# A change to a kernel

A Trainium2 kernel in raw Bass. Each change is traced through the code before it is run; then its result is given, and at the end why.

## The inputs

From the reference program:

~~~python
D_MODEL = 1024
BATCH = 1
SEQ = 512
DEPTH = 2
N_MIXERS = 2
N_POOL_LAYERS = (DEPTH + N_MIXERS - 1) // N_MIXERS
N_MLA_LAYERS = DEPTH // N_MIXERS
EXPAND = 2
POOL_WIDTH = EXPAND * D_MODEL
POOL_WINDOWS = (2, 4, 8, 16)
N_POOL_GROUPS = len(POOL_WINDOWS)
POOL_GROUP = POOL_WIDTH // N_POOL_GROUPS
N_HEADS = 16
QK_NOPE_DIM = 128
QK_ROPE_DIM = 64
QK_HEAD_DIM = QK_NOPE_DIM + QK_ROPE_DIM
V_HEAD_DIM = 128
Q_LORA_RANK = 384
KV_LORA_RANK = 256
MLA_WIDTH = N_HEADS * V_HEAD_DIM
MLA_IN_WIDTH = Q_LORA_RANK + KV_LORA_RANK + QK_ROPE_DIM + MLA_WIDTH
ROPE_THETA = 10000.0
Q_BLOCK = 128
EPS = 1e-6
DEPTH_2 = 1
ATT_PATTERNS = ((128, 1), (512, 4), (2048, 16))
ATT_GROUPS = len(ATT_PATTERNS)
ATT_HEADS = 8
ATT_HEAD_DIM = 64
ATT_WIDTH = ATT_HEADS * ATT_HEAD_DIM
ATT_BLOCK = 128
RWKV_WIDTH = D_MODEL
RWKV_HEAD_DIM = 64
RWKV_HEADS = RWKV_WIDTH // RWKV_HEAD_DIM
DECAY_LORA = 64
AAA_LORA = 64
GATE_LORA = 160
D_FF = 2816
CONV_WIDTH = 3
N_BRANCHES = 2
RMS_EPS = 1e-6
def setup_inputs(seed=0):
    out = dict(first_inputs(seed))
    for name, value in second_inputs(seed + 1).items():
        if name != "x":
            out[name + "_2"] = value
    return out
def setup_inputs(seed=0):
    import zlib
    import numpy as np
    out = dict(_drawn_inputs(seed))
    spreads = {}
    factors = {'pool_norm': 3.812,
     'pool_scale': 6.007,
     'mla_norm': 8.0,
     'mla_q_norm': 8.0,
     'mla_kv_norm': 8.0,
     'b_ada_2': 2.833,
     'norm1_w_2': 6.232,
     'b_gate_2': 8.0,
     'w2_2': 173.986,
     'a0_2': 8.0,
     'k_k_2': 200.0,
     'k_a_2': 8.0,
     'lnx_w_2': 200.0,
     'lnx_b_2': 200.0,
     'norm2_w_2': 29.568,
     'conv_b_2': 64.0,
     'w0_2': 7.651,
     'w_att_out_2': 2.76}
    for name, (base, spread) in spreads.items():
        noise = np.random.default_rng([zlib.crc32(name.encode()), seed]).standard_normal(out[name].shape)
        drawn = base * np.exp(spread * noise) if base else spread * noise
        out[name] = __import__('jax').numpy.asarray(drawn.astype(out[name].dtype))
    for name, factor in factors.items():
        out[name] = (out[name] * factor).astype(out[name].dtype)
    return out
~~~

## The kernel

This version passes the check below. Parts that the changes do not touch are left out, as marked.

~~~python
from contextlib import ExitStack, nullcontext
import numpy as np
import concourse.bass as bass
from concourse import mybir
P = 128
S = 512
D = 1024
DT = D // P
EPS = 1e-6
POOL_WINDOWS = (2, 4, 8, 16)
PAD = 16
HEADS = 16
# ... lines 13 to 23 left out
PAIRS = D // P
# ... lines 25 to 28 left out
FT = D_FF // P
# ... lines 30 to 56 left out
STRIP0 = {}
for _name, _n, _m in STREAM:
    STRIP0[_name] = sum(n * m for _, n, m in STREAM[:len(STRIP0)])
# ... lines 60 to 85 left out
HEAD_STRIPS = [("q", 0), ("kv", 0)]
# ... lines 87 to 111 left out
        before = sum(2 if k % m != 1 else 1 for k in range(n + 1) if (k - n) % 2 == 0)
        return (STRIP0[ph] // 2 + before) * 16
    before = STRIP0[ph] // 2 + j // 2 + 1
# ... lines 115 to 130 left out
def att_rows(blocks):
    rows = []
# ... lines 133 to 150 left out
GRAM_TAKEN = {name: n + 1 for n, name in enumerate(("D", "DA", "U", "E16", "E32", "ak", "qb", "qk"))}
GRAM_MADE = {name: n + 1 for n, name in enumerate(("D", "A", "ak", "qb", "qk"))}
def levels_taken(k):
    return sum(len(level) for level in LEVELS[:k])
def level_made(w, k):
    return sum(len(level) > w for level in LEVELS[:k]) + 1
TAKEN_ALL = levels_taken(len(LEVELS))
MADE_ALL = [sum(len(level) > w for level in LEVELS) for w in range(2)]
HEAD_ROWS = (slice(0, CH), slice(CH, P))
# ... lines 160 to 167 stand in the diff
def build(nc, a, out):
    with ExitStack() as ctx:
        def sb(name, shape, dt=F32, stack=None):
            return (stack or ctx).enter_context(nc.sbuf_tensor(name, shape, dt))
        sems = {}
        def sem(name):
            if name not in sems:
                sems[name] = ctx.enter_context(nc.semaphore(name))
            return sems[name]
        bank = [ctx.enter_context(nc.psum_tensor(f"bank{b}", [P, S], F32)) for b in range(8)]
        scratch = nc.dram_tensor("stat_scratch", [4, S * ATT_HEADS], F32, kind="Internal").ap()
        x_kept = nc.dram_tensor("x_kept", [P, DT * S], F32, kind="Internal").ap()
        gates_kept = nc.dram_tensor("gates_kept", [PAIRS, 2, P, S], F32, kind="Internal").ap()
# ... lines 181 to 186 left out
        xT = sb("xT", [P, DT * S])
# ... lines 188 to 213 left out
        def tile(buf, i):
            return buf[:, i * S:(i + 1) * S]
# ... lines 216 to 259 left out
        with ExitStack() as st:
# ... lines 261 to 275 left out
            with ExitStack() as st2:
                yr = sb("yr", [P, PAIRS * S], F32, st2)
                with ExitStack() as st3:
                    wlow = sb("wlow", [P, S], F32, st3)
                    glow = sb("glow", [P, 2 * S], F32, st3)
# ... lines 281 to 284 left out
                    pcol = [sb(f"pcol{b}", [P, 16], F32, st3) for b in range(3)]
# ... lines 286 to 288 left out
                    vT = [sb(f"vT{b}", [P, S], F32, st3) for b in range(2)]
# ... lines 290 to 303 left out
                    Rr = sb("Rr", [P, S], F32, st3)
                    Kr = sb("Kr", [P, S], F32, st3)
# ... lines 306 to 329 left out
        V, A, G, M = nc.vector, nc.scalar, nc.gpsimd, nc.tensor
        products_done, raw_split = sem("products_done"), sem("raw_split")
        raw_loaded = [sem(f"raw_loaded{b}") for b in range(2)]
        evac = [sem(f"bank_taken{b}") for b in range(4)]
# ... lines 334 to 336 left out
        fill = lambda ph, b: FILL0[ph][b]
# ... lines 338 to 345 left out
        def gate_dst(p, j):
            return bank[GATE_BANK[min(p, 2)][j]]
# ... lines 348 to 373 left out
        def strip_source(ph, i, j):
# ... lines 375 to 384 left out
            if ph in ("mz", "heads"):
                kind, pair = ("z", j) if ph == "mz" else HEAD_STRIPS[j]
# ... lines 387 to 414 left out
        for name, rows in VEC_ROWS:
            full = a[name]
            if name == "mu_shift_2":
                vec_dmas.append((VEC0[name] + 26, 1, 32, full[0:1, 26 * P:RWKV_IN]))
                full, rows = full[:, 0:26 * P], 26
# ... lines 420 to 465 left out
                    sp.dma_start(x_kept, xT[:, :]).then_inc(sem("x_kept"), 16)
# ... lines 467 to 487 left out
        def _(pool):
# ... lines 489 to 542 left out
            def split_strips(ph, n, m, i):
                    for j in range(m):
                        s = STRIP0[ph] + i * m + j
                        par = s % 2 if ph == "rkv" else j % 2
                        _, K, W = strip_source(ph, i, j)
# ... lines 548 to 642 left out
        def add_squares(dve, name, d, which=None):
# ... lines 644 to 646 left out
            add = V.tensor_tensor(acc, acc, x, ALU.add) if d else V.tensor_copy(acc, x)
# ... lines 648 to 679 left out
        h_out = [(hH[d], hL[d]) for d in range(DT)]
# ... lines 681 to 684 left out
        def _(pe):
            def strip_ready(s, half):
                pe.wait_ge(raw_split, split_value(s, half))
            def product(dst, slot, W, c0, cw, acts, first=True, last=True, half_at=None, strip=None, ready=None):
                n = len(acts)
                for k in range(n):
                    if strip is not None and k in (0, first_half(n)):
                        strip_ready(strip, int(k > 0))
                    if ready is not None:
                        pe.wait_ge(ready[0], ready[1] + k)
                    wh = whi[slot][:, k * W + c0:k * W + c0 + cw]
                    wl = wlo[slot][:, k * W + c0:k * W + c0 + cw]
                    M.matmul(dst, wh, acts[k][0], start=(first and k == 0), stop=False)
                    M.matmul(dst, wh, acts[k][1], start=False, stop=False)
                    mm = M.matmul(dst, wl, acts[k][0], start=False, stop=(last and k == n - 1))
                    if half_at is not None and k + 1 == half_at:
                        mm.then_inc(products_done, 1)
                return mm
            def bank_free(ph, b, n):
                if isinstance(n, int) and fill(ph, b) + n == 0:
                    return
                pe.wait_ge(evac[b], fill(ph, b) + n)
# ... lines 707 to 749 left out
            def out_product(ph, acts, ready):
                with pe.Fori(0, 2) as i:
                    for nn in range(2):
                        for half in range(2):
                            pe.wait_ge(ready, half * 8 + 8)
                            s = STRIP0[ph] + i * 4 + nn * 2 + half
                            for j in range(2):
# ... lines 757 to 759 left out
                                product(bank[b][:, :], half, 256, j * P, P, acts[half * 8:half * 8 + 8],
                                        first=(half == 0), last=(half == 1), strip=s if j == 0 else None)\
# ... lines 762 to 808 left out
            def take_bank(name, i):
                b, n = HEAD_USE[name, i]
                if n > 0:
                    pe.wait_ge(evac[b], n)
# ... lines 813 to 817 left out
            def z_slice(i, n):
# ... lines 819 to 825 left out
                if k == DT - 1:
                    mm.then_inc(products_done, 1)
            def q_slice(i, n):
# ... lines 829 to 836 left out
                if n in (5, 8):
                    mm.then_inc(products_done, 1)
            def k_slice(i, n):
# ... lines 840 to 849 left out
                if n == 3:
                    mm.then_inc(products_done, 1)
            def v_slice(i, n):
# ... lines 853 to 862 left out
                if n == 7:
                    mm.then_inc(products_done, 1)
            def out_slice(g, n):
# ... lines 866 to 874 left out
                if k == 7:
                    mm.then_inc(products_done, 1)
# ... lines 877 to 892 left out
            def attention(i):
# ... lines 894 to 927 left out
                pe.wait_ge(evac[HEAD_USE["k0", i][0]], HEAD_USE["k0", i][1] + 1)
                pe.wait_ge(evac[HEAD_USE["k1", i][0]], HEAD_USE["k1", i][1] + 1)
# ... lines 930 to 980 left out
            with pe.Fori(0, 2) as i:
                for nn in range(2):
                    two_tiles("mla_out", STRIP0["mla_out"] + i * 2 + nn, nn, i,
# ... lines 984 to 986 left out
            units_before = 0
            for g in range(3):
                sg = STRIP0["att"] + g * 6
                if g == 0:
# ... lines 991 to 998 stand in the diff
                    if U >= 4:
                        pe.wait_ge(sem("att.exp"), U - 2)
                    blocks = units[u][1]
                    base = (units[u][0] // 2) * S
                    for n, (qb, kb0, nk, c0) in enumerate(att_rows(blocks)):
                        for h in range(2):
                            rows = slice(h * 64, h * 64 + 64)
                            M.matmul(bank[score_slot(U + h)][:, c0:c0 + nk * P],
                                     aq[rows, base + qb * P:base + (qb + 1) * P],
                                     ak[rows, base + kb0 * P:base + (kb0 + nk) * P],
                                     start=(n == 0), stop=False, skip_group_check=True)
                    for h in range(2):
# ... lines 1011 to 1024 left out
                        mm.then_inc(sem("att.s"), 1)
                for j in range(2):
                    if j == 1:
                        scores(0)
                    for blk in range(4):
# ... lines 1030 to 1040 left out
                        if blk % 2 == 1:
                            mm.then_inc(products_done, 1)
                def values_taken(banks):
                    for b in banks:
                        pe.wait_ge(evac[b], fill("att", b) + 3 * g + 3)
                def turned(u):
                    U = units_before + u
                    pe.wait_ge(sem("att.exp"), U + 1)
                    if U >= 1:
                        pe.wait_ge(sem("att.te"), U)
# ... lines 1051 to 1053 left out
                    mm.then_inc(sem("att.t"), 1)
                def values(t):
                    u, blocks = 2 * t, units[2 * t][1]
                    pair = units[u][0] // 2
                    first = u == 0 or units[u - 1][0] // 2 != pair
                    pe.wait_ge(sem("att.te"), units_before + u + 2)
                    if first and 4 * g + pair > 0:
                        pe.wait_ge(sem("att.num"), 4 * g + pair)
                    for n, (qb, kb) in enumerate(blocks):
                        for c in range(2):
                            v0 = kb * S + (2 * pair + c) * 64
                            mm = M.matmul(bank[7][c * 64:c * 64 + 64, qb * P:(qb + 1) * P], av[:, v0:v0 + 64],
                                          apT[(units_before + u + c) % 4][:, n * P:(n + 1) * P],
                                          start=(first and n == 0), stop=True, skip_group_check=True)
# ... lines 1068 to 1089 stand in the diff
                    if 2 * t + 4 < len(units):
                        scores(2 * t + 4)
# ... lines 1092 to 1099 stand in the diff
                part, i = divmod(n, 3)
                turn, k = divmod(part, DT)
                j = GATE_ORDER[min(p, 1)][turn]
                s, odd, dst = STRIP0["rkv"] + p * 3 + 2, p % 2, gate_dst(p, j)
                if i == 0 and turn == 0 and k in (0, first_half(DT)):
                    strip_ready(s, int(k > 0))
                wh, wl = [w[odd][:, k * 256 + j * P:k * 256 + (j + 1) * P] for w in (whi, wlo)]
                mm = M.matmul(dst[:, :], wl if i == 2 else wh, h_out[k][int(i == 1)],
                              start=(k == 0 and i == 0), stop=(k == DT - 1 and i == 2))
                if k == DT - 1 and i == 2:
                    mm.then_inc(products_done, 1)
            def rkv_slice(p, odd, n):
# ... lines 1112 to 1123 left out
                if k == DT - 1 or (z == 2 and k == 0):
                    mm.then_inc(products_done, 1)
# ... lines 1126 to 1134 left out
            def lora_products(q):
                pe.wait_ge(sem("lw.ld"), (q + 1) * 32)
                if q == 0:
                    pe.wait_ge(sem("lora.act"), 1)
                    pe.wait_ge(evac[3], fill("lora", 3) + 1)
                    pe.wait_ge(sem("att.num"), 12)
                else:
                    pe.wait_ge(sem("rk.sig"), q)
                if q == 1:
                    pe.wait_ge(sem("cmb.used"), 4)
                    pe.wait_ge(sem("gt.taken"), 1)
                M.matmul(lora_bank(q)[:, :], lw2[0:64, :], wlow[0:64, :], start=True, stop=True)
                M.matmul(bank[7][:, :], lw2[64:128, :], wlow[64:128, :], start=True, stop=True)\
                    .then_inc(sem("rk.lora"), 1)
# ... lines 1149 to 1156 left out
            def bonus_sums(q):
                pe.wait_ge(sem("rk.bon"), q + 1)
                if q >= 2:
                    pe.wait_ge(sem("gt.taken"), 2 * q + 2)
                M.matmul(bank[6][:, :], same[64][:, :], Rr[:, :], start=True, stop=True)\
                    .then_inc(sem("rk.bs"), 1)
# ... lines 1163 to 1173 left out
            def wide_part(q):
                def rkv(lo, hi):
                    for n in range(lo, hi):
                        rkv_slice(q, q % 2, n)
                lora_products(q)
                rkv(0, 2)
                if q >= 2:
                    variances(q - 2)
                rkv(2, 8)
                if q >= 2:
                    pe.wait_ge(sem("inv.dve"), q * TAKEN_ALL)
                    bonus_sums(q - 1)
                else:
                    pe.wait_ge(sem("gt.taken"), 2)
                rkv(8, 16)
                if q >= 2:
                    key_norms(q)
# ... lines 1191 to 1199 stand in the diff
                for n in range(3 * DT):
                    gate_part(q, n)
                pe.wait_ge(sem("rk.bonus"), q)
                pe.wait_ge(sem("rk.y"), q)
                for n in range(3 * DT, 6 * DT):
                    gate_part(q, n)
            def mix_part(kind, i, half, k, n):
                K, dst = (4 if kind == "a" else PAIRS), bank[MIX_BANK[kind][i % 2][half]]
                if n == 0 and k == 0:
                    if i >= 2:
                        pe.wait_ge(sem("mx.att_taken" if kind == "a" else "mx.r_taken"), 2 * (i - 2) + half + 1)
                    elif (kind, i, half) == ("r", 0, 1):
# ... lines 1212 to 1230 left out
                if k == K - 1 and n == 1:
                    mm.then_inc(products_done, 1)
                if k == K - 1 and n == 2:
                    mm.then_inc(sem("mx.att" if kind == "a" else "mx.rr"), 1)
# ... lines 1235 to 1261 left out
            def gram(q, name):
                b, left, right = {"D": (1, bT, aT[q % 2]), "A": (0, aT[q % 2], bT), "ak": (7, kkT, aT[q % 2]),
                                  "qb": (0, bT, rT[q % 2]), "qk": (7, kkT, rT[q % 2])}[name]
                if name == "D":
                    pe.wait_ge(sem("rk.kr"), q + 1)
                    pe.wait_ge(evac[1], fill("rkv", 1) + min(q + 1 + (q == 0), PAIRS))
                elif name == "A":
                    pe.wait_ge(sem("gt.taken"), 2 * q + 2)
                    pe.wait_ge(evac[0], fill("rkv", 0) + min(q + 1 + (q == 0), PAIRS))
# ... lines 1271 to 1277 left out
            def turn(b, x, signal, by=identity):
# ... lines 1279 to 1292 left out
                               identity if right == "I" else inv_t[right]).then_inc(sem(f"inv.pe{w}"), 1)
# ... lines 1294 to 1341 left out
            def chain(p):
# ... lines 1343 to 1356 left out
                pe.wait_ge(evac[2], fill("rkv", 2) + min(p + 2, PAIRS))
# ... lines 1358 to 1362 left out
                else:
                    pe.wait_ge(sem("gt.taken"), 4)
# ... lines 1365 to 1461 left out
            for u in range(4):
                i, nn = divmod(u, 2)
                for kk_ in range(3):
# ... lines 1465 to 1467 left out
                    for j in range(2):
# ... lines 1469 to 1471 left out
                        product(bank[b][:, :], j6 % 2, 256, j * P, P, acts, first=(kk_ == 0),
                                last=(kk_ == 2), strip=STRIP0["down"] + i * 6 + j6 if j == 0 else None,
                                ready=(sem("up.lo"), UP_CREDIT + k0 + 1) if u == 0 and j == 0 else None)\
                            .then_inc(products_done, 1)
# ... lines 1476 to 1486 left out
        def _(act):
# ... lines 1488 to 1493 left out
            def product_ready(s, half):
                act.wait_ge(products_done, done_value(s, half))
# ... lines 1496 to 1506 left out
            for g in range(4):
                s0 = STRIP0["pool"] + 6 * g
                for t in range(4):
# ... lines 1510 to 1513 left out
                    A.copy(upad[n % 2][:, PAD:PAD + S], bank[t][:, :]).then_inc(evac[t], 1)
                for t in range(4):
                    if g >= 1:
                        act.wait_ge(evac[t], 3 * g)
                    product_ready(s0 + 2 + t // 2, t % 2)
                    A.activation(tile(zp, t), bank[t][:, :], ACT.Silu).then_inc(evac[t], 1)
            act_norm(act, "n_mla", xt, D, lambda e, d: e.wait_ge(*out_tile_taken("pool_out", d)), h_out)
# ... lines 1521 to 1524 left out
            for t, (s, half, b) in enumerate(((0, 0, 0), (0, 1, 1), (1, 0, 2), (1, 1, 3), (2, 1, 0))):
                product_ready(s0 + s, half)
                A.copy(lat_t[t], bank[b][:, :]).then_inc(evac[b], 1)
            act.wait_ge(sem("trig.r"), 1)
            A.activation(sinT[:, :], tile(ang, 0), ACT.Sin).then_inc(sem("trig.s"), 1)
            A.activation(tile(ang, 1), tile(ang, 0), ACT.Sin, scale=0.5).then_inc(sem("trig.s"), 1)
# ... lines 1531 to 1533 left out
            def take_z(i, j):
                for half in range(2):
                    product_ready(STRIP0["mz"] + i * 2 + j, half)
                    A.activation(dtile(zm, i * 4 + j * 2 + half), bank[j * 2 + half][:, :], ACT.Silu)\
                        .then_inc(evac[j * 2 + half], 1)
# ... lines 1539 to 1545 left out
            def take_queries(i):
                head_products("q", i, 0)
                for h in range(2):
                    b = HEAD_USE[f"q{h}", i][0]
                    A.copy(tile(qT, h), bank[b][:, :]).then_inc(evac[b], 1)
            def take_keys(i):
                head_products("kv", i, 0)
                for h in range(2):
                    b = HEAD_USE[f"k{h}", i][0]
                    A.activation(tile(kT, h), bank[b][:, :], ACT.Copy, scale=QK_SCALE).then_inc(evac[b], 1)
            def take_values(i):
# ... lines 1557 to 1559 left out
                for n, name in enumerate(("va", "vb")):
                    b = HEAD_USE[name, i][0]
                    A.copy(vN[:, n * 512:(n + 1) * 512], bank[b][:, :]).then_inc(evac[b], 1)
            def take_condition(i):
                b = HEAD_USE["ada", i][0]
                act.wait_ge(sem("ada.col"), i + 1)
                A.copy(ada[:, i * 6:(i + 1) * 6], bank[b][:, 0:6]).then_inc(evac[b], 1)
            def upper_part(t):
                act.wait_ge(sem("m.y"), t // 2 * 4 + 4)
                A.copy(y2H[:, t * S:(t + 1) * S], tile(zm, t)).then_inc(sem("m.hi"), 1)
            def attention(i):
# ... lines 1571 to 1577 left out
                def take_turned(u):
# ... lines 1579 to 1582 left out
                    A.copy(probT[u % 2][:, 0:w], turn_bank[:, 0:w]).then_inc(sem("m.te"), 1)
# ... lines 1584 to 1649 left out
            act_upper(act, "n_1", h_out, [ada[:, d:d + 1] for d in range(DT)])
            act.wait_ge(sem("norm.lo"), NORM0["n_1"]["lo"] + DT)
            units_before = 0
            for g in range(3):
                sg = STRIP0["att"] + g * 6
# ... lines 1655 to 1665 stand in the diff
                    U = units_before + u
                    act.wait_ge(sem("att.max"), U + 1)
                    if U >= 2:
                        act.wait_ge(sem("att.t"), U - 1)
                    for qb, kb0, nk, c0 in att_rows(blocks):
# ... lines 1671 to 1673 left out
                    ex.then_inc(sem("att.exp"), 1)
                exponentials(0)
                exponentials(1)
                for b in range(4):
                    product_ready(sg + 5, b // 2)
                    A.copy(tile(av, b), bank[b][:, :]).then_inc(evac[b], 1)
                def take_pair(u):
                    h = units[u][0]
                    act.wait_ge(sem("att.pv"), units_before + u + 1)
                    A.copy(tile(num[g], h // 2), bank[7][:, :]).then_inc(sem("att.num"), 1)
# ... lines 1684 to 1691 left out
            act.wait_ge(sem("att.exp"), units_before)
            act.wait_ge(sem("att.max"), units_before)
# ... lines 1694 to 1712 left out
            act.wait_ge(sem("att.pv"), units_before)
            for dst, src in lora_loads(0):
                act.dma_start(dst, src).then_inc(sem("lw.ld"), 16)
            def load_lora(p):
                for dst, src in lora_loads(p):
                    act.dma_start(dst, src).then_inc(sem("lw.ld"), 16)
            def sigmoids(q):
                act.wait_ge(sem("rk.lora"), q + 1)
                if q > 0:
                    act.wait_ge(sem("rk.kr"), q)
                pc = pcol[q % 3]
                act.wait_ge(sem("rk.pc"), q + 1)
                A.activation(lwd[:, :], lora_bank(q)[:, :], ACT.Sigmoid, bias=pc[:, 3:4])
                A.activation(aa[:, :], bank[7][:, :], ACT.Sigmoid, bias=pc[:, 4:5]).then_inc(sem("rk.sig"), 1)
            for pr in range(4):
                if pr >= 1:
                    act.wait_ge(sem("cmb.pe"), pr)
                for g in range(3):
                    f = (fac0 if g == 0 else fac[:, 32 * g:32 * g + 32])[:, :]
                    f = f.rearrange("p (k h) -> p k h", k=4)[:, :, 2 * pr:2 * pr + 2]
# ... lines 1733 to 1742 stand in the diff
                if pr == 2:
                    sigmoids(0)
                    load_lora(1)
            def load_gate(p):
                act.wait_ge(sem("rk.g"), p + 1)
# ... lines 1748 to 1750 left out
            def load_mix_gates(i):
                if i == 0:
                    act.wait_ge(sem("gt.kept"), 16 * 2)
                    act.wait_ge(sem("rk.kr"), PAIRS)
                    act.wait_ge(sem("inv.dve"), PAIRS * TAKEN_ALL)
                else:
                    act.wait_ge(sem("gt.kept"), 16 * (2 * i + 2))
# ... lines 1758 to 1768 left out
            def key_squares(q):
                act.wait_ge(sem("rk.kk"), q + 1)
                A.activation(tile(sq, 0), kk[:, :], ACT.Square).then_inc(sem("rk.sq"), 1)
            def key_lengths(q):
                act.wait_ge(sem("rk.ss"), q + 1)
                A.activation(tile(sq, 1), bank[3][:, :], ACT.Sqrt).then_inc(sem("rk.nr"), 1)
            def decays(q):
                act.wait_ge(sem("rk.lp"), q + 1)
                A.activation(epos[:, :], cc[:, :], ACT.Exp)
                A.activation(fade[q % 2][:, 0:CHUNKS - 1], fade[q % 2][:, 0:CHUNKS - 1], ACT.Exp)
                A.activation(lwd[:, :], lwd[:, :], ACT.Exp)
                act.drain()
                A.activation(cc[:, :], cc[:, :], ACT.Exp, scale=-1.0).then_inc(sem("rk.ex"), 1)
# ... lines 1782 to 1785 left out
            def wide_part(q):
                more = q < PAIRS
                if q >= 2:
                    load_gate(q - 2)
                if q == PAIRS:
                    load_mix_gates(0)
                if more:
                    sigmoids(q)
                    if q + 1 < PAIRS:
                        load_lora(q + 1)
                if more:
                    decays(q)
                    key_squares(q)
                if q >= 2:
# ... lines 1800 to 1814 stand in the diff
                    A.copy(rhs[:, :], bank[2][:, c * CH:(c + 1) * CH]).then_inc(sem("sq.re"), 1)
                for c in range(CHUNKS):
                    cs = slice(c * CH, (c + 1) * CH)
                    take_right_side(c)
                    act.wait_ge(sem("sq.sa"), p * CHUNKS + c + 1)
                    A.copy(sa[:, :], bank[5][:, cs]).then_inc(sem("sq.se"), 1)
                    if c + 1 < CHUNKS:
                        act.wait_ge(sem("sq.s"), p * (CHUNKS - 1) + c + 1)
                        A.activation(state[:, :], bank[4][:, cs], ACT.Copy, scale=fade[p % 2][:, c:c + 1])\
                            .then_inc(sem("sq.st"), 1)
                act.wait_ge(sem("sq.y"), p + 1)
                act.wait_ge(sem("rk.y"), p + 1)
                A.activation(gn_y[:, :], bank[3][:, :], ACT.Copy, scale=SCAN_SCALE ** -2).then_inc(sem("gn.y"), 1)
# ... lines 1828 to 1836 stand in the diff
                if p + 2 <= PAIRS:
                    wide_part(p + 2)
                    if p + 2 < PAIRS:
                        take_gates(p + 2)
                    else:
# ... lines 1842 to 1847 left out
            act_norm(act, "n_2", xt, D, lambda e, d: e.wait_ge(*out_tile_taken("wo", d)), h_out,
                     [ada[:, 3 * DT + d:3 * DT + d + 1] for d in range(DT)])
            act.wait_ge(sem("norm.lo"), NORM0["n_2"]["lo"] + DT)
            with act.Fori(0, 11) as i:
                s0 = STRIP0["up"] + i * 2
                for t in range(4):
# ... lines 1854 to 1856 left out
                    A.activation(tile(sq if t < 2 else hf, t % 2), bank[t][:, :], ACT.Identity,
                                 scale=dcol("conv_w_2", n + 4 * FT), bias=dcol("conv_b_2", n))\
                        .then_inc(sem("up.tap"), 1)
                    if t >= 2:
                        act.wait_ge(evac[t - 2], fill("up", t - 2) + i + 1)
# ... lines 1862 to 1866 left out
            for d in range(DT - 1):
# ... lines 1868 to 1871 left out
                if d == DT - 3:
                    act.wait_ge(raw_split, split_value(STRIP0["down"] + 11, 1))
# ... lines 1874 to 1881 left out
            for t in (1, 3):
                y = ytok[:, t * D:(t + 1) * D]
                A.activation(y, y, ACT.Copy, scale=rinv4[:, t:t + 1]).then_inc(sem("fin.act"), 1)
        @block.vector
        def _(dve):
            def product_ready(s, half):
                dve.wait_ge(products_done, done_value(s, half))
# ... lines 1889 to 1893 left out
            for u in range(8):
                t, half = divmod(u, 2)
                dve.wait_ge(sem("xt.t"), u + 1)
                V.tensor_copy(x4[:, half * 4:half * 4 + 4, t * P:(t + 1) * P],
                              bank[4 + u % 3][:, :].rearrange("p (d t) -> p d t", d=4)).then_inc(sem("xt.taken"), 1)
            dve.wait_ge(sem("gain.t"), 1)
            V.tensor_copy(vec[:, 0:DT], bank[3][:, 0:DT]).then_inc(sem("gain.taken"), 1)
# ... lines 1901 to 1936 left out
            for g, w in enumerate(POOL_WINDOWS):
                s0 = STRIP0["pool"] + 6 * g
                for t in range(4):
                    u = upad[t % 2]
                    dve.wait_ge(evac[t], 3 * g + 1)
# ... lines 1942 to 1958 left out
                for t in range(4):
                    product_ready(s0 + 4 + t // 2, t % 2)
                    dve.wait_ge(evac[t], 3 * g + 2)
                    y = tmp[t % 2][:, 0:S]
                    V.scalar_tensor_tensor(y, bank[t][:, :], col("pool_scale", 4 * g + t), tile(zp, t),
                                           ALU.mult, ALU.mult).then_inc(evac[t], 1)
# ... lines 1965 to 1967 left out
            def residual(ph, strips, last, name, gate=None, squares=(None,)):
                for t in range(DT):
                    product_ready(STRIP0[ph] + t // 4 * 2 * strips + t // 2 % 2 * strips + last, t % 2)
                    b = t // 2 % 2 * 2 + t % 2
                    add = V.tensor_tensor(xt[t], bank[b][:, :], xt[t], ALU.add) if gate is None else \
                        V.scalar_tensor_tensor(xt[t], bank[b][:, :], ada[:, gate + t:gate + t + 1], xt[t],
                                               ALU.mult, ALU.add)
                    add.then_inc(evac[b], 1)
# ... lines 1976 to 2002 left out
            def rotate(x, t, turned, rows):
                V.tensor_tensor(t, x[0:rows, :], cosT[0:rows, :], ALU.mult)
                for q in range(0, rows, 32):
                    o = q ^ 32
                    last = V.tensor_tensor(turned[q:q + 32, :], x[o:o + 32, :], sinT[q:q + 32, :], ALU.mult)
                return last
            product_ready(STRIP0["lat"] + 3, 1)
            rotate(bank[2], a2_[0:64, :], a1_, 64).then_inc(evac[2], 1)
# ... lines 2011 to 2032 left out
            def attention(i):
# ... lines 2034 to 2065 left out
                def take_z():
                    for j in range(2):
# ... lines 2068 to 2070 left out
                        cp.then_inc(evac[b], 1)
# ... lines 2072 to 2134 left out
            def take_out(g):
                for j in range(2):
                    product_ready(HEAD_S["o", g], j)
                    b = HEAD_USE[f"o{j}", g][0]
                    V.tensor_tensor(xt[2 * g + j], bank[b][:, :], xt[2 * g + j], ALU.add).then_inc(evac[b], 1)
# ... lines 2140 to 2146 left out
            dve.wait_ge(evac[HEAD_USE["ada", HEAD_PAIRS - 1][0]], HEAD_USE["ada", HEAD_PAIRS - 1][1] + 1)
# ... lines 2148 to 2169 left out
            for g in range(3):
                units = att_units(g)
                def maxima(u):
                    h, blocks = units[u]
                    U = units_before + u
                    dve.wait_ge(sem("att.s"), U + 1)
                    rows = att_rows(blocks)
# ... lines 2177 to 2184 left out
                    last.then_inc(sem("att.max"), 1)
                def take_turned(u):
                    U = units_before + u
                    w = len(units[u][1]) * P
                    dve.wait_ge(sem("att.t"), U + 1)
                    if U >= 4:
                        dve.wait_ge(sem("att.pv"), U // 2 * 2 - 2)
                    V.tensor_copy(apT[U % 4][:, 0:w], bank[6][:, 0:w]).then_inc(sem("att.te"), 1)
# ... lines 2193 to 2206 left out
            for g in range(3):
                last = V.tensor_tensor(facs[g], zden[:, :], negs[g], ALU.subtract)
# ... lines 2209 to 2213 left out
            V.tensor_tensor(zden[:, :], dens[0], dens[1], ALU.add)
            dve.drain()
            V.tensor_tensor(zden[:, :], zden[:, :], dens[2], ALU.add)
# ... lines 2217 to 2219 left out
            for g in range(3):
                last = V.tensor_tensor(facs[g], facs[g], zden[:, :], ALU.mult)
            last.then_inc(sem("st.f"), 1)
            def shifted(z, mu_c, rest, out_, rows=P):
                V.tensor_scalar(out_, z[0:rows, :], rest, None, ALU.mult)
# ... lines 2225 to 2231 stand in the diff
                dve.drain()
            def by_chunk(x):
                return x.rearrange("p (c t) -> p c t", c=CHUNKS)
            def masked(dst, x, name):
                m = chunk_mask[name][:, :].unsqueeze(1).to_broadcast([P, CHUNKS, CH])
                return V.tensor_tensor(by_chunk(dst[:, :]), by_chunk(x[:, :]), m, ALU.mult)
            def columns_of(q):
                pc = pcol[q % 3]
                V.tensor_copy(pc[:, 0:3], vec[:, mu:mu + 24].rearrange("p (j r) -> p j r", j=3)[:, :, q:q + 1])
                w0 = VEC0["w0_2"]
                V.tensor_copy(pc[:, 3:10], vec[:, w0:w0 + 56].rearrange("p (j r) -> p j r", j=7)[:, :, q:q + 1])
                V.tensor_copy(pc[:, 10:11], one_minus_ka[:, q:q + 1])
                V.tensor_copy(pc[:, 11:14], one_minus_mu[:, 0:24].rearrange("p (j r) -> p j r", j=3)[:, :, q:q + 1])
                dve.drain()
                V.memset(pc[:, 14:15], 0.0).then_inc(sem("rk.pc"), 1)
# ... lines 2247 to 2253 stand in the diff
                V.tensor_scalar(kk[:, :], Kr[:, :], pcol[q % 3][:, 5:6], None, ALU.mult).then_inc(sem("rk.kk"), 1)
            def log_decays(q):
                dve.wait_ge(sem("rk.sig"), q + 1)
                V.tensor_scalar(lwd[:, :], lwd[:, :], -float(np.exp(-0.5)), None, ALU.mult)
                dve.drain()
                V.tensor_tensor_scan(cc[:, :], restart[:, :], lwd[:, :], 0.0, ALU.mult, ALU.add)
                dve.drain()
                V.tensor_copy(mid[:, :], cc[:, CH // 2 - 1:S:CH])
                dve.drain()
                V.tensor_tensor(by_chunk(cc[:, :]), by_chunk(cc[:, :]),
                                mid[:, :].unsqueeze(2).to_broadcast([P, CHUNKS, CH]), ALU.subtract)
                dve.drain()
                V.tensor_tensor(fade[q % 2][:, 0:CHUNKS - 1], cc[:, CH - 1:S - CH:CH], mid[:, 1:CHUNKS], ALU.add)
                V.tensor_tensor(lwd[:, :], cc[:, :], lwd[:, :], ALU.subtract).then_inc(sem("rk.lp"), 1)
# ... lines 2268 to 2275 left out
            def decayed_keys(q):
                pc, par = pcol[q % 3], q % 2
# ... lines 2278 to 2290 left out
                V.scalar_tensor_tensor(Rr[:, :], Kr[:, :], pc[:, 7:8], Rr[:, :], ALU.mult, ALU.mult)\
                    .then_inc(sem("rk.bon"), 1)
            def take_bonus(q):
                dve.wait_ge(sem("rk.bs"), q + 1)
                V.tensor_tensor(bonus[q % 2][:, :], bank[6][:, :], vT[q % 2][:, :], ALU.mult).then_inc(sem("rk.bonus"), 1)
            def finished(p):
                x, pc = gn_x, pcol[p % 3]
# ... lines 2298 to 2300 left out
                V.scalar_tensor_tensor(x[:, :], gn_y[:, :], pc[:, 8:9], gn_dev[:, :], ALU.mult, ALU.mult)
                dve.drain()
                V.scalar_tensor_tensor(x[:, :], x[:, :], pc[:, 9:10], bonus[p % 2][:, :], ALU.add, ALU.add)
# ... lines 2304 to 2306 left out
                dve.drain()
            def late_row(k):
                split(tile(rH, k), tile(rL, k), tile(yr, k)).then_inc(sem("mx.late"), 1)
                dve.drain()
            def wide_part(q):
# ... lines 2312 to 2318 stand in the diff
                take_bonus(q - 1)
                if more:
                    take_product(q, 0, Rr)
                if q >= 2:
                    finished(q - 2)
                if more:
                    take_product(q, 2, vT[q % 2])
            def prepared(q):
                def gram(name):
                    dve.wait_ge(sem("rk.gram"), q * 5 + GRAM_MADE[name])
                def taken(dst, b, mask):
# ... lines 2330 to 2373 left out
            def combine(pr):
                dve.wait_ge(sem("cmb.pe"), pr + 1)
                n_ = [tile(num[g], pr) for g in range(3)]
                for g in range(3):
                    last = V.tensor_tensor(n_[g], n_[g], bank[4 + g][:, :], ALU.mult)
                last.then_inc(sem("cmb.used"), 1)
                dve.drain()
                V.tensor_tensor(n_[1], n_[1], n_[2], ALU.add)
                dve.drain()
                V.tensor_tensor(tile(at, pr).rearrange("p (q b) -> p b q", b=4), n_[1].rearrange("p (b q) -> p b q", b=4),
                                n_[0].rearrange("p (q b) -> p b q", b=4), ALU.add).then_inc(sem("att.at"), 1)
            V.memset(restart[:, :], 1.0)
# ... lines 2386 to 2391 stand in the diff
            combine(1)
            dve.drain()
            take_product(0, 0, Rr)
            combine(2)
            log_decays(0)
            combine(3)
            dve.drain()
            take_product(0, 2, vT[0])
# ... lines 2400 to 2402 left out
            wide_part(1)
            dve.wait_ge(sem("x_kept"), 16)
# ... lines 2405 to 2417 left out
            for i in range(4):
                for half in range(2):
                    dve.wait_ge(sem("mx.sig"), i * 4 + half + 1)
                    dve.wait_ge(sem("mx.att"), i * 2 + half + 1)
# ... lines 2422 to 2440 left out
            with dve.Fori(0, 11) as i:
                for t in range(4):
# ... lines 2443 to 2448 left out
                    V.scalar_tensor_tensor(acc[:, 2:S], u[:, 0:S - 2], dcol("conv_w_2", n), acc[:, 2:S],
                                           ALU.mult, ALU.add).then_inc(evac[t], 1)
# ... lines 2451 to 2462 left out
            for t in range(DT):
                product_ready(STRIP0["down"] + t // 4 * 6 + t // 2 % 2 * 3 + 2, t % 2)
                b = t // 2 % 2 * 2 + t % 2
                V.scalar_tensor_tensor(xt[t], bank[b][:, :], ada[:, 5 * DT + t:5 * DT + t + 1], xt[t],
                                       ALU.mult, ALU.add).then_inc(evac[b], 1)
# ... lines 2468 to 2500 left out
~~~

## The check

Each version is built for the chip and then run in the instruction-level simulator with its race detector on. The run must end, and the outputs must be finite and agree with the reference within bounds. A version can fail by a data race, a semaphore race, a deadlock, NaN or inf, wrong values, a read of memory that it has not written, or a refusal by the build. The simulator fills memory that was never written with NaN and refuses most reads of bytes that still belong to an earlier tile.

## Change 1, to the kernel above

~~~diff
--- before.py
+++ after.py
@@ -160,8 +160,7 @@
 HELD = (5, 6)
 GATE_BANK = ((0, 7), (4, 5), (0, 6))
 GATE_ORDER = ((1, 0), (0, 1))
-GATES_BESIDE = {6: (0, 24), 12: (24, 27), 14: (27, 30), 16: (30, 33), 17: (33, 36), 19: (36, 39), 20: (39, 42),
-                21: (42, 45), 23: (45, 48)}
+GATES_BESIDE = {3: (0, 20), 6: (20, 34), 15: (34, 48)}
 MIX_BANK = {"a": ((0, 1), (5, 3)), "r": ((7, 6), (4, 2))}
 EARLY_ROWS = 6
 LEVEL_BANK = ((1, 6),) * 7 + ((7,), (6,))
@@ -991,8 +990,13 @@
                     four_tiles("att", sg, 0, h_out, (sem("norm.lo"), NORM0["n_1"]["lo"] + 1))
                 for kind in range(2):
                     for j in range(2):
-                        if kind or (g and j):
+                        if kind:
                             two_tiles("att", sg + kind * 2 + j, j, 3 * g + kind, h_out)
+                        elif g and j:
+                            for b in range(2):
+                                bank_free("att", b, 3 * g)
+                                product(bank[b][:, :], 1, 256, b * P, P, h_out, strip=None if b else sg + 1)\
+                                    .then_inc(products_done, 1)
                 units = att_units(g)
                 def scores(u):
                     U = units_before + u
@@ -1068,22 +1072,22 @@
                     mm.then_inc(sem("att.pv"), 2)
                 def following(j):
                     if g + 1 < ATT_GROUPS:
-                        bank_free("att", j, 3 * g + 3)
-                        product(bank[j][:, :], 0, 256, j * P, P, h_out, strip=sg + 6 if j == 0 else None)\
+                        bank_free("att", 2 + j, 3 * g + 3)
+                        product(bank[2 + j][:, :], 0, 256, j * P, P, h_out, strip=sg + 6 if j == 0 else None)\
                             .then_inc(products_done, 1)
                     elif j == 0:
-                        bank_free("lora", 0, 0)
-                        product(bank[0][:, :], 0, P, 0, P, h_out, half_at=1, strip=STRIP0["lora"])\
+                        bank_free("lora", 2, 0)
+                        product(bank[2][:, :], 0, P, 0, P, h_out, half_at=1, strip=STRIP0["lora"])\
                             .then_inc(products_done, 1)
                 for t in range(len(units) // 2):
+                    if 2 * t + 2 == len(units):
+                        following(0)
                     turned(2 * t)
                     if t == 0:
                         values_taken((0, 1))
                         scores(2)
                     else:
                         values(t - 1)
-                    if 2 * t + 2 == len(units):
-                        following(0)
                     turned(2 * t + 1)
                     if t == 0:
                         values_taken((2, 3))
@@ -1092,8 +1096,8 @@
                 following(1)
                 values(len(units) // 2 - 1)
                 units_before += len(units)
-            bank_free("lora", 2, 0)
-            product(bank[2][:, :], 1, 160, 0, P, h_out, strip=STRIP0["lora"] + 1).then_inc(products_done, 1)
+            bank_free("lora", 0, 0)
+            product(bank[0][:, :], 1, 160, 0, P, h_out, strip=STRIP0["lora"] + 1).then_inc(products_done, 1)
             bank_free("lora", 3, 0)
             product(bank[3][0:32, :], 1, 160, P, 32, h_out).then_inc(products_done, 1)
             def gate_part(p, n):
@@ -1191,9 +1195,10 @@
                 rkv(16, 20)
                 if q >= 2:
                     gate(q - 2, q)
+                else:
+                    bonus_sums(0)
                 rkv(20, 24)
                 if q == 1:
-                    bonus_sums(0)
                     key_norms(1)
             def gates(q):
                 pe.wait_ge(evac[0], fill("rkv", 0) + q + 1)
@@ -1655,11 +1660,12 @@
                 for kind, dst in ((0, aq), (1, ak)):
                     for t in range(4):
                         product_ready(sg + kind * 2 + t // 2, t % 2)
-                        o, x = tile(dst, t), bank[t][:, :]
+                        b = (t + 2) % 4 if g and kind == 0 else t
+                        o, x = tile(dst, t), bank[b][:, :]
                         if g:
                             o, x = o.rearrange("p (b q) -> p b q", b=4), x.rearrange("p (q b) -> p b q", b=4)
                         A.activation(o, x, ACT.Copy, scale=ATT_DIM ** -0.5 if kind == 0 else 1.0)\
-                            .then_inc(evac[t], 1)
+                            .then_inc(evac[b], 1)
                 units = att_units(g)
                 def exponentials(u):
                     h, blocks = units[u]
@@ -1733,10 +1739,10 @@
                     A.copy(spread[g][:, :].rearrange("p (k h e) -> p k h e", k=4, h=2),
                            f.unsqueeze(3).to_broadcast([P, 4, 2, 64])).then_inc(sem("cmb.f"), 1)
                 if pr == 0:
-                    act.wait_ge(evac[0], fill("lora", 0) + 1)
+                    act.wait_ge(evac[2], fill("lora", 2) + 1)
                     A.activation(wlow[0:64, :], wlow[0:64, :], ACT.Tanh).then_inc(sem("lora.act"), 1)
                 if pr == 1:
-                    for b in (2, 3):
+                    for b in (0, 3):
                         act.wait_ge(evac[b], fill("lora", b) + 1)
                     A.activation(tile(glow, 0), tile(glow, 0), ACT.Sigmoid)
                     A.activation(glow[0:32, S:2 * S], glow[0:32, S:2 * S], ACT.Sigmoid).then_inc(sem("lora.act"), 1)
@@ -1800,15 +1806,22 @@
                     deviations(q - 2)
                 if more:
                     key_lengths(q)
+            def take_gate(q, turn):
+                j = GATE_ORDER[min(q, 1)][turn]
+                if turn == 0:
+                    if q < 2:
+                        act.wait_ge(sem("x_kept"), 16)
+                    else:
+                        act.wait_ge(sem("gt.kept"), (q - 1) * 16)
+                product_ready(STRIP0["rkv"] + q * 3 + 2, turn)
+                A.copy(tile(xT, q % 2 * 2 + j), gate_dst(q, j)[:, :]).then_inc(sem("gt.taken"), 1)
             def take_gates(q):
-                for turn, j in enumerate(GATE_ORDER[min(q, 1)]):
-                    if turn == 0:
-                        if q < 2:
-                            act.wait_ge(sem("x_kept"), 16)
-                        else:
-                            act.wait_ge(sem("gt.kept"), (q - 1) * 16)
-                    product_ready(STRIP0["rkv"] + q * 3 + 2, turn)
-                    A.copy(tile(xT, q % 2 * 2 + j), gate_dst(q, j)[:, :]).then_inc(sem("gt.taken"), 1)
+                take_gate(q, 0)
+                take_gate(q, 1)
+            def first_term(z, out_):
+                product_ready(STRIP0["rkv"] + 3 + z // 2, (1, 0, 1)[z])
+                A.activation(out_[:, :], bank[z][:, :], ACT.Copy, scale=pcol[1][:, 11 + z:12 + z])\
+                    .then_inc(sem(f"rk.first{z}"), 1)
             def chain(p):
                 def take_right_side(c):
                     act.wait_ge(sem("sq.r"), p * CHUNKS + c + 1)
@@ -1828,9 +1841,19 @@
                 A.activation(gn_sq[:, :], bank[3][:, :], ACT.Square, scale=SCAN_SCALE ** -2).then_inc(sem("gn.q"), 1)
             key_squares(0)
             key_lengths(0)
+            take_gate(0, 0)
             decays(0)
-            take_gates(0)
-            wide_part(1)
+            take_gate(0, 1)
+            act.wait_ge(sem("rk.bon"), 1)
+            first_term(1, Kr)
+            sigmoids(1)
+            load_lora(2)
+            act.wait_ge(sem("rk.bs"), 1)
+            first_term(0, Rr)
+            first_term(2, vT[1])
+            key_squares(1)
+            decays(1)
+            key_lengths(1)
             take_gates(1)
             for p in range(PAIRS):
                 chain(p)
@@ -2225,7 +2248,7 @@
                 dve.drain()
                 return V.scalar_tensor_tensor(out_[:, 1:S], z[0:rows, 0:S - 1], mu_c, out_[:, 1:S], ALU.mult, ALU.add)
             mu = VEC0["mu_shift_2"]
-            for n, (b, half, out_, rows) in enumerate(((0, (0, 1), wlow[:, :], P), (2, (1, 0), tile(glow, 0), P),
+            for n, (b, half, out_, rows) in enumerate(((2, (0, 1), wlow[:, :], P), (0, (1, 0), tile(glow, 0), P),
                                                        (3, (1, 1), glow[0:32, S:2 * S], 32))):
                 product_ready(STRIP0["lora"] + half[0], half[1])
                 shifted(bank[b], vec[0:rows, mu + 24 + n:mu + 25 + n], one_minus_mu[0:rows, 24 + n:25 + n], out_, rows).then_inc(evac[b], 1)
@@ -2247,7 +2270,12 @@
             def take_product(q, z, out_):
                 pc = pcol[q % 3]
                 product_ready(STRIP0["rkv"] + q * 3 + z // 2, (1, 0, 1)[z])
-                shifted(bank[z], pc[:, z:z + 1], pc[:, 11 + z:12 + z], out_[:, :]).then_inc(evac[z], 1)
+                if q == 1:
+                    dve.wait_ge(sem(f"rk.first{z}"), 1)
+                    V.scalar_tensor_tensor(out_[:, 1:S], bank[z][:, 0:S - 1], pc[:, z:z + 1], out_[:, 1:S],
+                                           ALU.mult, ALU.add).then_inc(evac[z], 1)
+                else:
+                    shifted(bank[z], pc[:, z:z + 1], pc[:, 11 + z:12 + z], out_[:, :]).then_inc(evac[z], 1)
                 dve.drain()
             def take_key(q):
                 take_product(q, 1, Kr)
@@ -2312,7 +2340,10 @@
                 more = q < PAIRS
                 if q >= 2:
                     dve.wait_ge(sem("gn.y"), q - 1)
-                if more:
+                if q == 1:
+                    take_key(1)
+                    log_decays(1)
+                elif more:
                     columns_of(q)
                     log_decays(q)
                     take_key(q)
@@ -2386,6 +2417,7 @@
             dve.drain()
             V.memset(restart[:, 0:S:CH], 0.0)
             columns_of(0)
+            columns_of(1)
             take_key(0)
             dve.wait_ge(sem("att.num"), 12)
             combine(0)
~~~

### Trace

1. The hunks, in order.
- `GATES_BESIDE`: steps 3, 6 and 15 with ranges (0,20), (20,34), (34,48).
- PE att: for g≥1 the second query strip goes to banks 0 and 1, slot 1.
- PE `following`: banks 2 and 3 instead of 0 and 1; the first call moves ahead of `turned(2 * t)`; lora strip 0 goes to bank 2.
- PE lora strip 1 goes to bank 0.
- PE `wide_part(1)`: `bonus_sums(0)` goes between `rkv(16, 20)` and `rkv(20, 24)`.
- ACT: query tile t reads bank (t+2)%4 for g≥1; the tanh and sigmoid waits swap evac[0] and evac[2].
- ACT: `take_gate` is split out, `first_term` is new, and the q=1 part is written out in a new order.
- DVE: lora banks swap; `take_product(1, …)` adds only the shifted term; `take_key(1)` precedes `log_decays(1)`; `columns_of(1)` moves early.

2. Bank counts in att. Each bank is taken three times per g (q, k, v). For g=1, query tiles 0..3 lie in banks 2, 3, 0, 1. PE writes banks 2 and 3 after `bank_free("att", 2 + j, 3 * g + 3)`, evaluated at g=0: fill+3. Banks 0 and 1 use `bank_free("att", b, 3 * g)` at g=1, also fill+3. ACT releases `evac[b]` once per bank, so each reaches fill+4, and k waits with index 3g+1 = 4. At g=2 the numbers are 6 and 7. Columns `b * P` of slot 1 give tiles 2 and 3, and (2+2)%4=0, (3+2)%4=1 match. One `products_done` increment per tile remains, in the same strip order.

3. Do scores still live in the banks `following` now writes? `score_slot` is left out. The printed evidence: `scores(0)` is issued among the value products, so it cannot be in a value bank still in use; `values_taken((0, 1))` stands before `scores(2)`. The old `following(0)` wrote bank 0 only after the exp wait of the last even unit, and bank 1 after that of the last odd unit. That fits the moving pair being banks 0 and 1. Banks 2 and 3 then carry no scores, and moving `following(0)` earlier costs no ordering. Banks 0 and 1 are rewritten only after every `turned(u)`, which waits `att.exp` up to the last unit; exp itself waits `att.max`. Both readers are finished. The moved call waits only for ACT's value copies and the strip split, neither of which needs `turned`.

4. Lora. PE order of increments is bank 2 (k=0, then end), bank 0, bank 3. DVE reads `(2, (0, 1))`, `(0, (1, 0))`, `(3, (1, 1))`: the same order. Each bank gets one evac, so the rkv fills do not move. Tanh on `wlow` waits evac[2], whose increment comes with the shifted write to `wlow`; the `glow` sigmoids wait 0 and 3. Closed.

5. Can the new ACT order stall? `take_gate(0, 0)` now precedes `decays(0)`. It needs `x_kept` and gate turn 0 (j=1, bank 7). PE's first 24 gate parts of q=0 need no rk.ex. `take_gate(0, 1)` needs the second 24 parts, which wait evac[0] of q=0, given by `take_product(0, 0, Rr)` after `combine(1)`. `lora_products(1)` gets gt.taken 1, and `rkv(8, 16)` gets 2. The PE calls around the gate parts of q=0 are left out, but nothing printed puts a decay result before them.

6. The first-term chain. ACT waits `rk.bon` ≥ 1, then needs product z=1 of q=1. PE gives it from `rkv(0, 8)`, which needs rk.sig 1, cmb.used 4 and gt.taken 1, all earlier. `sigmoids(1)` needs rk.lora 2, issued before those products, and rk.kr 1. DVE must already have given rk.kr before `wide_part(1)`, because `log_decays(1)` inside it waits on rk.sig 2, which needs it. ACT then waits rk.bs 1: PE passes rkv(8,16), rkv(16,20) and `bonus_sums(0)` with gt.taken 2, rk.bon 1, the q=0 evacuations of banks 0 and 2 and the strip split. Then first_term(0) runs, and first_term(2) waits for rkv(20,24), free of ACT. `key_squares(1)` needs DVE's `take_key(1)`, held only by rk.first1. PE `key_norms(1)` comes after. `decays(1)` needs rk.lp 2 after rk.sig 2. No cycle.

7. Overwrites. Is `Kr` still read when ACT writes it? The `rk.bon` instruction reads Kr and writes Rr on DVE, and ACT waits for it. `Rr` is read by PE in `bonus_sums(0)`; ACT waits `rk.bs` ≥ 1 before `first_term(0, Rr)`. `vT[1]` has its first use at q=1; bonus 0 reads vT[0]. `kk` is now rewritten before rk.sig 2, but its ACT reader `key_squares(0)` is earlier than first_term(1) in ACT's strict FIFO, and key_norms(0) had to see its result. `sq` tile 0 was read by PE before rk.ss 1.

8. Is `pcol[1]` ready for ACT? `columns_of(1)` drains and then increments rk.pc; the rk.bon instruction is much later on DVE, behind that drain. The column read, 11+z, is written before the drain. `sigmoids(1)` waits rk.pc 2; the counts 1 and 2 keep their order, and pcol has three buffers, so q=0 keeps its own.

9. Arithmetic and PSUM sharing. ACT writes z·(1−mu) over all of S, column 0 included; DVE adds mu·z[t−1] on 1:S, the same as `shifted`. ACT reads bank z before `rk.first{z}`, and DVE reads it after, so the two never meet in one bank, which the Trainium skill's PSUM page calls a collision even for two reads. evac[z] follows DVE, so PE's next write is behind both. PSUM to SBUF with a [P,1] scale is legal for ScalarE, and the DVE operation has one PSUM tensor input.

10. `bonus_sums(0)` into bank 6 earlier: combine's use ended with cmb.used 4, waited in `lora_products(1)`. `take_bonus(0)` waits rk.bs, and the q=1 gates use banks 4 and 5.

11. `GATES_BESIDE`: the ranges 0–20–34–48 join without gap and keep the order, 48 = 6·DT. Its use is left out. `GATE_BANK[1]` = (4, 5) and the chain's `gt.taken` 4 wait suggest gates(1) beside the first inversion, whose `LEVEL_BANK` is 1, 6, 7: disjoint. Whether steps 3 and 15 exist and bring no bank conflict cannot be read from the printed lines. By then key_norms(1), behind ACT's sigmoids(1), should have released any lora bank.

12. Weighing. No printed line gives a fault. The riskiest new access is ACT's write of `Rr` and `Kr` while q=0 may still be using them; `act.wait_ge(sem("rk.bs"), 1)` and `act.wait_ge(sem("rk.bon"), 1)` close it. The remaining risk is in the unseen use of `GATES_BESIDE` and in `score_slot`, where a bank race or a stall would show first. The forecast is a pass.

Verdict before the run: it passes the check (chance of passing: 78 in 100).

### Result

The version passed the check. It also gave the right result on a Trainium2 chip.

## Why change 1 passed

A near version failed with a data race:

~~~text
PsumBankConflict: PSUM bank conflict (core 0): PE WRITE(bank0) and the earlier DVE READ(bank0) both use PSUM bank 0, partitions 0-31, and nothing orders them: the earlier instruction is DVE instruction #761 and engine PE is only synchronized with DVE instructions through #760.
Prior Instruction I-17640 : DVE TensorReduce wait:S[att.s]>=15 out=[dt.float32@nmax_set+22:[[96, 128], [8, 2]]] in=[dt.float32@bank0_set:[[512, 128], [256, 2], [1, 256]]] op=AluOpType.max axis=AxisListType.X negate=True  update:S[att.max]++1
[cut]
~~~

From that version to this one:

~~~diff
--- before.py
+++ after.py
@@ -991,6 +991,11 @@
                 for kind in range(2):
                     for j in range(2):
-                        if kind or (g and j):
+                        if kind:
                             two_tiles("att", sg + kind * 2 + j, j, 3 * g + kind, h_out)
+                        elif g and j:
+                            for b in range(2):
+                                bank_free("att", b, 3 * g)
+                                product(bank[b][:, :], 1, 256, b * P, P, h_out, strip=None if b else sg + 1)\
+                                    .then_inc(products_done, 1)
                 units = att_units(g)
                 def scores(u):
@@ -1068,10 +1073,10 @@
                 def following(j):
                     if g + 1 < ATT_GROUPS:
-                        bank_free("att", j, 3 * g + 3)
-                        product(bank[j][:, :], 0, 256, j * P, P, h_out, strip=sg + 6 if j == 0 else None)\
+                        bank_free("att", 2 + j, 3 * g + 3)
+                        product(bank[2 + j][:, :], 0, 256, j * P, P, h_out, strip=sg + 6 if j == 0 else None)\
                             .then_inc(products_done, 1)
                     elif j == 0:
-                        bank_free("lora", 0, 0)
-                        product(bank[0][:, :], 0, P, 0, P, h_out, half_at=1, strip=STRIP0["lora"])\
+                        bank_free("lora", 2, 0)
+                        product(bank[2][:, :], 0, P, 0, P, h_out, half_at=1, strip=STRIP0["lora"])\
                             .then_inc(products_done, 1)
                 for t in range(len(units) // 2):
@@ -1092,6 +1097,6 @@
                 values(len(units) // 2 - 1)
                 units_before += len(units)
-            bank_free("lora", 2, 0)
-            product(bank[2][:, :], 1, 160, 0, P, h_out, strip=STRIP0["lora"] + 1).then_inc(products_done, 1)
+            bank_free("lora", 0, 0)
+            product(bank[0][:, :], 1, 160, 0, P, h_out, strip=STRIP0["lora"] + 1).then_inc(products_done, 1)
             bank_free("lora", 3, 0)
             product(bank[3][0:32, :], 1, 160, P, 32, h_out).then_inc(products_done, 1)
@@ -1656,9 +1661,10 @@
                     for t in range(4):
                         product_ready(sg + kind * 2 + t // 2, t % 2)
-                        o, x = tile(dst, t), bank[t][:, :]
+                        b = (t + 2) % 4 if g and kind == 0 else t
+                        o, x = tile(dst, t), bank[b][:, :]
                         if g:
                             o, x = o.rearrange("p (b q) -> p b q", b=4), x.rearrange("p (q b) -> p b q", b=4)
                         A.activation(o, x, ACT.Copy, scale=ATT_DIM ** -0.5 if kind == 0 else 1.0)\
-                            .then_inc(evac[t], 1)
+                            .then_inc(evac[b], 1)
                 units = att_units(g)
                 def exponentials(u):
@@ -1734,8 +1740,8 @@
                            f.unsqueeze(3).to_broadcast([P, 4, 2, 64])).then_inc(sem("cmb.f"), 1)
                 if pr == 0:
-                    act.wait_ge(evac[0], fill("lora", 0) + 1)
+                    act.wait_ge(evac[2], fill("lora", 2) + 1)
                     A.activation(wlow[0:64, :], wlow[0:64, :], ACT.Tanh).then_inc(sem("lora.act"), 1)
                 if pr == 1:
-                    for b in (2, 3):
+                    for b in (0, 3):
                         act.wait_ge(evac[b], fill("lora", b) + 1)
                     A.activation(tile(glow, 0), tile(glow, 0), ACT.Sigmoid)
@@ -2243,5 +2249,5 @@
                 return V.scalar_tensor_tensor(out_[:, 1:S], z[0:rows, 0:S - 1], mu_c, out_[:, 1:S], ALU.mult, ALU.add)
             mu = VEC0["mu_shift_2"]
-            for n, (b, half, out_, rows) in enumerate(((0, (0, 1), wlow[:, :], P), (2, (1, 0), tile(glow, 0), P),
+            for n, (b, half, out_, rows) in enumerate(((2, (0, 1), wlow[:, :], P), (0, (1, 0), tile(glow, 0), P),
                                                        (3, (1, 1), glow[0:32, S:2 * S], 32))):
                 product_ready(STRIP0["lora"] + half[0], half[1])
~~~

The easiest place to break was `following(0)`, moved ahead of the last `turned(2 * t)`. In the near version it still wrote `product(bank[j][:, :], 0, 256, j * P, P, h_out, ...)`, so j=0 wrote bank 0. The message names PE's write to bank0 against DVE `TensorReduce`, `op=AluOpType.max`, `wait:S[att.s]>=15`, `update:S[att.max]++1`, reading `bank0_set`: the maxima of unit index 14 were still reading scores there. PE was ordered only through DVE #760, one instruction short.

PE learns that such a read has finished through `pe.wait_ge(sem("att.exp"), U + 1)` in `turned`, because ACT's exponentials first wait `att.max` at U + 1. The early call precedes that wait for the last even unit. `bank_free` counts evacuations by `evac`, not score reads.

Here the early call writes `product(bank[2 + j][:, :], ...)`, or `bank[2]` for lora. Banks 0 and 1 get their next product, `product(bank[b][:, :], 1, 256, b * P, P, h_out, ...)` or the lora `bank[0]` product, only after the group's last `turned`. ACT's `b = (t + 2) % 4 if g and kind == 0 else t` and DVE's swapped lora tuple read the matching banks. The deciding rule, bank conflicts even between different engines' reads and writes, comes from the message and the Trainium skill's PSUM page.

The trace in hindsight. Step 3 decided it: it found that the moved call leaves banks 0 and 1 and that their rewrite follows every `turned(u)`. The near version's message confirms bank 0 as a score bank. Step 3 inferred `score_slot`, which is left out, from printed order; the pass settles in the simulator that banks 2 and 3 are safe. Step 5 rested on left-out PE calls around the gate parts of q=0, and step 11 on the unseen use of `GATES_BESIDE`; both doubts are settled by the passing run. Step 7's `key_norms(0)` and `sq` remarks also lean on lines not printed.

To carry over. When a matmul group is issued earlier than a wait, check every reader of its target bank that the wait covered, including readers counted by another semaphore than the bank's own evacuation count, and check that consumers follow a bank renaming.
